# A change to a kernel

A Trainium2 kernel in raw Bass. Each change is traced through the code before it is run; then its result is given, and at the end why.

## The inputs

From the reference program:

~~~python
D_MODEL = 1024
BATCH = 1
SEQ = 512
DEPTH = 2
RET_HEADS = 4
RET_QK_DIM = D_MODEL // RET_HEADS
RET_V_DIM = 2 * RET_QK_DIM
RET_QK_W = RET_HEADS * RET_QK_DIM
RET_V_W = RET_HEADS * RET_V_DIM
RET_CHUNK = 128
ROPE_BASE = 10000.0
SB_HEADS = 16
SB_DIM = 64
SB_W = SB_HEADS * SB_DIM
SB_BLOCK = 128
D_FF = 4 * D_MODEL
N_MOD = 6
EPS = 1e-6
GN_EPS = 1e-5
IN_SPLITS = (RET_QK_W, RET_QK_W, RET_V_W, RET_V_W, SB_W, SB_W, SB_W, D_MODEL, D_MODEL)
IN_W = sum(IN_SPLITS)
kernel_name = "hybrid_retention_stickbreaking_gated_block"
_drawn_inputs = setup_inputs
def setup_inputs(seed: int = 0) -> dict:
    key = jax.random.key(seed)
    ks = jax.random.split(key, 16)
    f32 = jnp.float32
    def w(k, shape, fan_in):
        return jax.random.normal(k, shape, f32) * (fan_in ** -0.5)
    def gain(k, shape):
        return 1.0 + 0.02 * jax.random.normal(k, shape, f32)
    return {
        "x": jax.random.normal(ks[0], (BATCH, SEQ, D_MODEL), f32),
        "c": jax.random.normal(ks[1], (BATCH, D_MODEL), f32),
        "norm_mix_g": gain(ks[2], (DEPTH, D_MODEL)),
        "w_in": w(ks[3], (DEPTH, D_MODEL, IN_W), D_MODEL),
        "w_ret_out": w(ks[4], (DEPTH, RET_V_W, D_MODEL), RET_V_W),
        "w_sb_out": w(ks[5], (DEPTH, SB_W, D_MODEL), SB_W),
        "w_mix_out": w(ks[6], (DEPTH, D_MODEL, D_MODEL), D_MODEL),
        "norm_mlp_g": gain(ks[7], (DEPTH, D_MODEL)),
        "w_up": w(ks[8], (DEPTH, D_MODEL, D_FF), D_MODEL),
        "w_down": w(ks[9], (DEPTH, D_FF, D_MODEL), D_FF),
        "w_ada": w(ks[10], (DEPTH, D_MODEL, N_MOD * D_MODEL), D_MODEL),
        "b_ada": 0.02 * jax.random.normal(ks[11], (DEPTH, N_MOD * D_MODEL), f32),
        "final_g": gain(ks[12], (D_MODEL,)),
    }
def setup_inputs(seed=0):
    import zlib
    import numpy as np
    out = dict(_drawn_inputs(seed))
    spreads = {}
    factors = {'norm_mix_g': 3.283, 'norm_mlp_g': 2.876, 'final_g': 2.878}
    for name, (base, spread) in spreads.items():
        noise = np.random.default_rng([zlib.crc32(name.encode()), seed]).standard_normal(out[name].shape)
        drawn = base * np.exp(spread * noise) if base else spread * noise
        out[name] = __import__('jax').numpy.asarray(drawn.astype(out[name].dtype))
    for name, factor in factors.items():
        out[name] = (out[name] * factor).astype(out[name].dtype)
    return out
~~~

## The kernel

This version passes the check below. Parts that the changes do not touch are left out, as marked.

~~~python
import math
from contextlib import ExitStack
import numpy as np
import concourse.bass as bass
from concourse import mybir
P = 128
D = 1024
SEQ = 512
DEPTH = 2
KT = D // P
TB = SEQ // P
UNIT = 256
IN_W = 11264
RET_HEADS, RET_QK, RET_V = 4, 256, 512
SB_HEADS, SB_DIM = 16, 64
# ... lines 16 to 52 left out
HALF = SEQ // 2
HALVES = (slice(0, HALF), slice(HALF, SEQ))
# ... lines 55 to 64 left out
PAIRS = KT // 2
T1, T2, T3, T4 = range(4)
# ... lines 67 to 71 left out
    layer, at = divmod(2 * pair + unit, LAYER_UNITS)
# ... lines 73 to 77 left out
        at = head_unit % RET_UNITS if head_unit < 2 * RET_UNITS else 0
# ... lines 79 to 82 left out
        self.eng, self.sem, self.base, self.count = eng, sem, 0, 0
# ... lines 84 to 91 left out
def hybrid_trunk(nc, x, c, norm_mix_g, w_in, w_ret_out, w_sb_out, w_mix_out, norm_mlp_g,
# ... lines 93 to 98 left out
    with ctx:
        def sb(name, shape, dt=f32):
            return ctx.enter_context(nc.sbuf_tensor(name, shape, dt))
        def sem(name):
            return ctx.enter_context(nc.semaphore(name))
# ... lines 104 to 107 left out
        y_hi = sb("y_hi", [P, KT, SEQ], f32r)
        y_lo = sb("y_lo", [P, KT, SEQ], f32r)
        first_y = nc.alloc_sbuf_tensor_at("first_y", [P, 2, KT, SEQ], f32, offset=y_base)
        ya_base = nc.sbuf_base
        ya = sb("ya", [P, KT, SEQ])
# ... lines 113 to 126 left out
        t_hi = nc.alloc_sbuf_tensor_at("t_hi", [P, 4, PAIRS, HALF], f32r, offset=slab_base)
        t_lo = nc.alloc_sbuf_tensor_at("t_lo", [P, 4, PAIRS, HALF], f32r, offset=work_base + 4 * 2048)
        wx_hi = nc.alloc_sbuf_tensor_at("wx_hi", [P, 2, 3, PAIRS, P], f32r, offset=work_base + 4 * 6144)
        wx_lo = nc.alloc_sbuf_tensor_at("wx_lo", [P, 2, 3, PAIRS, P], f32r, offset=ya_base)
# ... lines 131 to 133 left out
        before = sb("before", [P, P + 1])
# ... lines 135 to 162 left out
        x_tok = ya[:, :, :].rearrange("p a b -> p (a b)").rearrange("p (t d) -> p t d", t=TB)
        qk = part(0, 4, SEQ)
        qk_hi = y_hi[:, 4:8, :]
        v_lo = y_lo[:, 4:8, :]
        g_ret = part(4096, TB, SEQ)
        p_ret = part(P_AT, CAUSAL)
        p_hi = y_hi[:, 4:8, :].rearrange("p a b -> p (a b)")[:, 0:CAUSAL]
# ... lines 170 to 178 left out
        ada_rows = sb("ada_rows", [P, UNIT])
        v_next, v_sb = (part(at, TB, UNIT) for at in (0, 5120))
        terms = part(6144, 2, CAUSAL)
        causal_t, carry_t = slab[:, 0:CAUSAL], slab[:, CAUSAL:2 * CAUSAL]
        logits = slab[:, 2 * CAUSAL:4 * CAUSAL].rearrange("p (a n) -> p a n", a=2)
        gate_t = part(8704, SEQ)
        sg = part(0, KT, SEQ)
        merged_t = part(4096, 2, SEQ)
        relu_t = part(0, 2, SEQ)
        u_t = part(1024, 2, SEQ)
# ... lines 189 to 196 stand in the diff
        proj = ctx.enter_context(nc.psum_tensor("proj", [P, 2, SEQ], f32))
        att = ctx.enter_context(nc.psum_tensor("att", [P, 6, SEQ], f32))
        att_flat = att[:, :, :].rearrange("p b n -> p (b n)")
        at_layer = (part(6144, 2, SEQ), part(7168, SEQ))
        at_mlp = (part(0, 2, SEQ), part(1024, SEQ))
        TAIL_BANKS = (4, 5)
        def chain_bank(q):
            return att[:, q % 2, 0:HALF]
# ... lines 205 to 211 stand in the diff
            return att[:, 2 + g % 2, 0:HALF]
        def tail_late(j):
            return att[:, TAIL_BANKS[j], 0:HALF]
        def turned_out(t, half):
            return att[:, (2, 0)[t - 1] + half, :] if t in (1, 2) else proj[:, half, :]
        def final_ms(t):
            return att[:, 4:6, 0:1] if t else att[:, 1, 0:2].rearrange("p (a b) -> p a b", b=1)
# ... lines 219 to 224 left out
        def v_of(t):
            return att[:, 4 + t, :] if t < 2 else proj[:, t - 2, :]
# ... lines 227 to 266 left out
            sem("gate_used"), sem("merged_sum"), sem("merged_half"), sem("merged_ready"))
        u_ready, u_half, u_split = sem("u_ready"), sem("u_half"), sem("u_split")
        y_turned, y_stored, y_stored_dve = (
            sem("y_turned"), sem("y_stored"), sem("y_stored_dve"))
        dve_own, act_own = sem("dve_own"), sem("act_own")
        h_summed, t_made, t_half, t_ready = sem("h_summed"), sem("t_made"), sem("t_half"), sem("t_ready")
# ... lines 273 to 280 stand in the diff
        win_v, wret_v, wsb_v, wmix_v, wup_v, wdown_v, wada_v = map(
            tiles, (w_in, w_ret_out, w_sb_out, w_mix_out, w_up, w_down, w_ada))
        block = ctx.enter_context(nc.Block())
        @block.sync
        def _(sp):
            bias_rows = b_ada.rearrange("l (n p) -> (l n) p", p=P)
# ... lines 287 to 349 left out
        @block.gpsimd
        def _(pool):
# ... lines 352 to 369 left out
            pool.memset(ya[:, :, :], 0.0).then_inc(ya_cleared, 1)
            counted = 0
            def seven_low(layer, unit):
# ... lines 373 to 375 left out
                for k in range(0, KT, 2):
                    ins = pool.tensor_tensor(w_lo[:, 2 * s, k:k + 2, :], w_raw[:, s, k:k + 2, 0:P],
                                             w_hi[:, 2 * s, k:k + 2, :], ALU.subtract)
                ins.then_inc(seven_lo, 1)
                pool.wait_ge(seven_hi, 5 * q + 2)
                for k in range(0, KT, 4):
                    ins = pool.tensor_tensor(w_lo[:, 2 * s + 1, k:k + 4:2, :], sums_31[:, 0, k // 2:k // 2 + 2, :],
                                             w_hi[:, 2 * s + 1, k:k + 4:2, :], ALU.subtract)
                ins.then_inc(seven_lo, 1)
                pool.wait_ge(seven_hi, 5 * q + 3)
                for i in range(0, PAIRS, 2):
                    ins = pool.tensor_tensor(wx_lo[:, s, 0, i:i + 2, :], sums_31[:, 1, i:i + 2, :],
                                             wx_hi[:, s, 0, i:i + 2, :], ALU.subtract)
                ins.then_inc(seven_lo, 1)
                pool.wait_ge(seven_hi, 5 * q + 5)
                for k in range(1, KT, 4):
                    ins = pool.tensor_tensor(w_lo[:, 2 * s + 1, k:k + 3:2, :], w_raw[:, s, k:k + 3:2, P:2 * P],
                                             w_hi[:, 2 * s + 1, k:k + 3:2, :], ALU.subtract)
                ins.then_inc(lo_ready, 4)
            for layer in range(DEPTH):
                for unit, j, ks in low_order(layer):
# ... lines 397 to 403 left out
                    for k in range(ks.start, ks.stop, 2):
                        ins = pool.tensor_tensor(w_lo[:, slot, k:k + 2, :], w_raw[:, s, k:k + 2, P * j:P * (j + 1)],
                                                 w_hi[:, slot, k:k + 2, :], ALU.subtract)
                    ins.then_inc(lo_ready, (ks.stop - ks.start) // KH)
        @block.scalar
        def _(act):
# ... lines 410 to 424 left out
            for k in range(KT):
                if k % 2:
                    act.wait_ge(x_turned, k + 1)
                    act.activation(x_T[:, k, :], att[:, k % 6, :], ACT.Copy).then_inc(x_ready, 1)
# ... lines 429 to 432 left out
            def split_weights(pair, unit, j, part_of=None):
# ... lines 434 to 437 left out
                ins = act.activation(w_hi[:, 2 * s + j, ks, :], w_raw[:, s, ks, P * j:P * (j + 1)], ACT.Copy)
                if part_of != 0:
                    ins.then_inc(hi_ready, 2)
            def split_half(pair, unit, j, kh):
# ... lines 442 to 444 left out
                act.activation(w_hi[:, 2 * s + j, ks, :], w_raw[:, s, ks, P * j:P * (j + 1)],
                               ACT.Copy).then_inc(hi_ready, 1)
            def seven_split(pair, unit, which):
# ... lines 448 to 450 left out
                if which == 0:
                    act.wait_ge(raw_in[s], 16 * (pair + unit // 2 + 1))
                    ins = act.activation(w_hi[:, slot, :, :], w_raw[:, s, :, 0:P], ACT.Copy)
                elif which == 1:
                    act.wait_ge(sums_made, 3 * q + 1)
                    ins = act.activation(w_hi[:, slot + 1, 0:KT:2, :], sums_31[:, 0, :, :], ACT.Copy)
                elif which == 2:
# ... lines 458 to 464 stand in the diff
            def products(pair, unit, j):
                act.wait_ge(proj_done, 2 * plain(pair, unit) + j + 1)
            def added(pair, unit, half):
                act.wait_ge(bank_free[half], plain(pair, unit) + 2)
            def root(n, t):
                rstd = rstd_of(t)
                act.wait_ge(ms_done, 2 * n + t + 1)
                own.link(act.activation(rstd, rstd, ACT.Ln, bias=eps_c[:, :]))
                act.activation(rstd, rstd, ACT.Exp, scale=-0.5).then_inc(rstd_ready, 1)
            def copy_rows(i):
                act.wait_ge(rows_done, i + 1)
                cols = P * FIRST_PIECES[i][2]
                act.activation(row_sum[:, i % 2, 0:cols], att[:, 4 + i % 2, 0:cols], ACT.Copy).then_inc(rows_copied, 1)
            def final_root(t):
                act.wait_ge(ms_done, 4 * DEPTH + t + 1)
                own.link(act.activation(final_ms(t), final_ms(t), ACT.Ln, bias=eps_c[:, :]))
                act.activation(ret_rstd[:, 2 * t:2 * t + 2].rearrange("p (a b) -> p a b", b=1), final_ms(t),
                               ACT.Exp, scale=-0.5).then_inc(rstd_ready, 1)
                act.wait_ge(rstd_ready, 4 * DEPTH + t + 1)
            def store_second(t, turned):
                act.wait_ge(y_turned, turned)
                act.activation(x_tok[:, t, SEQ:2 * SEQ], turned_out(t, 1), ACT.Copy,
                               scale=final_rstd(t)).then_inc(y_stored, 1)
# ... lines 488 to 500 left out
            def first_root():
                act.wait_ge(ms_done, 2)
                own.link(act.activation(att[:, 0, :], att[:, 0, :], ACT.Ln, bias=eps_c[:, :]))
                act.activation(att[:, 0, :], att[:, 0, :], ACT.Exp, scale=-0.5).then_inc(rstd_ready, 2)
            def first_high(k):
# ... lines 506 to 510 left out
                else:
                    act.activation(h_hi[:, k, :], x_rooted[:, k - 4, :], ACT.Identity,
                                   bias=n_shift[:, k:k + 1], scale=n_scale[:, k:k + 1]).then_inc(h_half, 2)
# ... lines 514 to 560 left out
            def copy_ada(layer, i, batch):
                act.wait_ge(ada_added, 6 * layer + 3 * i + batch + 1)
                act.activation(ada_rows[:, :], att[:, ADA_BANK, 0:UNIT], ACT.Copy).then_inc(ada_copied, 1)
# ... lines 564 to 567 left out
            for layer in range(DEPTH):
# ... lines 569 to 588 left out
                for i in range(RET_LOOPS):
                    pair = first + RET_PAIRS * i
                    for j in range(2):
# ... lines 592 to 608 left out
                        for n in range(2):
                            act.wait_ge(qk_rotated, 2 * head + n + 1)
                            act.activation(qk_hi[:, 2 * n:2 * n + 2, :], qk[:, 2 * n:2 * n + 2, :],
                                           ACT.Copy).then_inc(qk_half, 1)
# ... lines 613 to 618 left out
                        for t in (2, 3, 0, 1):
                            act.activation(v_hi[:, t, :], v_of(t), ACT.Copy).then_inc(v_half, 1)
                        for half in range(2):
                            split_weights(pair, u + 5, half)
                        for n, j in enumerate((0, 1, 3, 2)):
                            act.wait_ge(probs_made, 4 * head + n + 1)
                            act.activation(p_hi[:, OFF[j]:OFF[j] + WID[j]], p_ret[:, OFF[j]:OFF[j] + WID[j]],
                                           ACT.Copy).then_inc(probs_half, 1)
                        for n in range(4):
                            if n == 2:
                                act.preload_act_table_set(EXP_LN)
                                act.wait_ge(moments_ready, head + 1)
                                own.link(act.activation(ret_rstd[:, :], moments[:, :, 1], ACT.Ln, bias=gn_eps_c[:, :],
                                                        scale=1.0 / RET_V))
                                act.activation(ret_rstd[:, :], ret_rstd[:, :], ACT.Exp,
                                               scale=-0.5).then_inc(ret_rstd_ready, 1)
                            unit, half = u + 4 + n // 2, n % 2
                            products(pair, unit, half)
                            act.activation(g_ret[:, n, :], proj[:, half, :], ACT.Sigmoid).then_inc(sig_ready, 1)
# ... lines 638 to 645 left out
                def store_k(pair, unit, half):
                    products(pair, unit, half)
                    act.activation(k_hi[:, half, :], proj[:, half, :], ACT.Copy).then_inc(k_half, 1)
                def store_q(pair, unit, half):
                    products(pair, unit, half)
                    act.activation(q_hi[:, half, :], proj[:, half, :], ACT.Copy,
                                   scale=SB_DIM ** -0.5).then_inc(q_half, 1)
                    split_weights(pair, unit + 2, half)
                def store_v(pair, unit, half, to=v_next):
                    products(pair, unit, half)
                    act.activation(to[:, 2 * half:2 * half + 2, :],
                                   proj[:, half, :].rearrange("p (a n) -> p a n", a=2),
                                   ACT.Copy).then_inc(bank_free[half], 1)
                def gate(pair, unit, half, dst, done):
                    products(pair, unit, half)
                    sigmoid(dst, proj[:, half, :]).then_inc(done, 1)
                    split_weights(pair, unit + 2, half)
                def logs(n):
                    for a in range(2):
                        act.wait_ge(z_done, 2 * n + a + 1)
                        own.link(act.activation(terms[:, a, :], scores_of(a), ACT.Abs))
                        own.link(act.activation(terms[:, a, :], terms[:, a, :], ACT.Exp, scale=-1.0))
# ... lines 668 to 671 left out
                def head_pair_out(n, tile):
                    act.wait_ge(sb_done, n + 1)
                    act.activation(y_hi[:, tile, :], att[:, SB_OUT_BANK:SB_OUT_BANK + 1, :], ACT.Copy).then_inc(sb_half, 1)
# ... lines 675 to 686 left out
                def group(pair, g, at, last):
                    n = 8 * layer + 2 * g
                    logs(n)
                    for half in range(2):
                        act.wait_ge(gate_used, 8 * layer + 2 * g + half + 1)
                        products(pair, at, half)
                        act.activation(gate_t, proj[:, half, :], ACT.Sigmoid).then_inc(bank_free[half], 1)
# ... lines 694 to 712 left out
                    if last:
                        products(pair, at + 2, 0)
                        act.activation(sg[:, 2, :], proj[:, 0, :], ACT.Sigmoid).then_inc(bank_free[0], 1)
                        split_weights(pair, at + 4, 0)
                        products(pair, at + 2, 1)
                        act.activation(sg[:, 3, :], proj[:, 1, :], ACT.Sigmoid).then_inc(bank_free[1], 1)
# ... lines 719 to 739 left out
                for m in range(4):
                    for half in range(2):
                        act.wait_ge(merged_sum, KT * layer + 2 * m + half + 1)
                        act.activation(h_hi[:, 2 * m + half, :], merged_t[:, half, :], ACT.Copy).then_inc(merged_half, 1)
# ... lines 744 to 747 left out
                        split_weights(first, MIX + m + 2, half)
                        added(first, MIX + m, half)
                        square(2 * layer + 1, 2 * m + half, at_mlp)
                norm_tail(2 * layer + 1, first, MIX + 2, at_mlp)
                def split_t(which):
                    act.wait_ge(t_made, 4 * layer + which + 1)
                    act.activation(t_hi[:, which, :, :], t_sum[:, which, :, :], ACT.Copy).then_inc(t_half, 1)
# ... lines 755 to 764 stand in the diff
                        if m < 3:
                            seven_split(pair, at + 1, which)
                        elif which in (0, 4):
                            split_weights(pair, at + 1, which // 4)
                    if m == 0:
                        products(pair - 4, MLP + 7, 1)
                    else:
# ... lines 772 to 789 stand in the diff
                    high_u(f, 2 * m)
# ... lines 791 to 797 stand in the diff
                    for m in range(4):
                        if f >= FIRST_SEVEN:
                            up_seven(pair, f, m)
                            continue
                        for half in range(2):
                            k = 2 * m + half
                            products(pair, MLP + m, half)
                            act.activation(relu_t[:, half, :], proj[:, half, :], ACT.Relu).then_inc(bank_free[half], 1)
                            act.wait_ge(u_ready, KT * (4 * layer + f) + k + 1)
                            act.activation(y_hi[:, k, :], u_t[:, half, :], ACT.Copy).then_inc(u_half, 1)
                            split_weights(pair, MLP + m + 2, half)
                def down(pair, f, last):
                    for m in range(4 if not last else 2 if layer < DEPTH - 1 else 3):
                        for half in range(2):
# ... lines 812 to 816 left out
                            elif not last:
                                for which in ((0,), (1, 2, 3, 4))[half]:
                                    seven_split(pair + 4, MLP, which)
                                if f == FIRST_SEVEN - 1:
                                    for which in ((T1, T2), (T3, T4))[half]:
# ... lines 822 to 840 left out
        @block.tensor
        def _(pe):
# ... lines 843 to 882 left out
            def first_products(ks, js=(0, 1)):
                for j in js:
# ... lines 885 to 887 left out
                    for k in ks:
                        if j == js[0]:
                            pe.wait_ge(h_ready, 2 * (k + 1))
                        for m, (w, a) in enumerate(((w_hi, h_hi), (w_hi, h_lo), (w_lo, h_hi))):
                            last = pe.matmul(proj[:, j, :], w[:, j, k, :], a[:, k, :],
# ... lines 893 to 929 left out
            def turn_ada(layer, i, batch):
                pe.wait_ge(ada_copied, 6 * layer + 3 * i + batch + 1)
                for j in range(2):
                    last = pe.transpose(att[:, ADA_BANK, UNIT + P * j:UNIT + P * (j + 1)],
                                        ada_rows[:, P * j:P * (j + 1)], ident[:, :])
# ... lines 935 to 1076 left out
            def normed_unit(n, pair, unit, buffers):
                for t in range(2):
                    k0 = 0
                    for step in (1, 1, 1, 1, 1, 1, 1, 1) if t == 0 else (1, 1, 1, 1, 4):
                        for j in range(2):
# ... lines 1082 to 1085 left out
                            for k in range(k0, k0 + step):
                                if j == 0:
                                    pe.wait_ge(h_ready, NORM_STEPS * n + KT * t + k + 1)
                                for m, (w, a) in enumerate(((w_hi, h_hi), (w_hi, h_lo), (w_lo, h_hi))):
                                    last = pe.matmul(proj[:, j, HALVES[t]], w[:, slot, k, :], a[:, k, HALVES[t]],
# ... lines 1091 to 1096 left out
            for layer in range(DEPTH):
                first = layer * LAYER_PAIRS
                for i in range(RET_LOOPS):
# ... lines 1100 to 1151 left out
                    first_unit(pair, 12, y_hi, y_lo, gated_ready, (4, 4))
                    for m in range(1, 4):
                        whole_unit(pair, 12 + m, y_hi, y_lo)
# ... lines 1155 to 1215 left out
                for m in range(6):
                    hi, lo, unit = (y_hi, y_lo, SB_OUT + m) if m < 4 else (h_hi, h_lo, SB_OUT + m)
# ... lines 1218 to 1222 left out
                def half_product(n, w, at, rows, bank, begins, ends):
                    for i in range(PAIRS):
                        for j, (b, a) in enumerate(((0, 0), (0, 1), (1, 0))):
                            last = pe.matmul(bank, w[b][at(i)], rows[a](i), start=begins and i == j == 0,
                                             stop=ends and i == PAIRS - 1 and j == 2, skip_group_check=True)
                    last.then_inc(made[n], 1)
                wx, wide, t = (wx_hi, wx_lo), (w_hi, w_lo), (t_hi, t_lo)
                def h_block(odd, tokens):
                    return [lambda i, h=h: h[:, 2 * i + odd, HALVES[tokens]] for h in (h_hi, h_lo)]
                def t_block(which):
                    return [lambda i, x=x: x[:, which, i, :] for x in t]
                def in_slot(slot, odd):
                    return lambda i: (slice(None), slot, 2 * i + odd, slice(None))
                def in_extra(s, n):
                    return lambda i: (slice(None), s, n, i, slice(None))
                def fourth(pair, f, m):
                    q, s = seven(layer, f, m), m % 2
                    pe.wait_ge(lo_ready, 8 * pair + 4 * (MLP + m) + 4 + LO_CREDIT)
                    pe.wait_ge(joined_22, q + 1)
                    half_product(4, wide, in_slot(2 * s + 1, 1), t_block(T4), chain_bank(q), False, True)
# ... lines 1243 to 1256 stand in the diff
                    pe.wait_ge(sums_lo, q + 1)
                    pe.wait_ge(first_copied, q + 1)
# ... lines 1259 to 1266 stand in the diff
                def quarter(pair, f):
                    for m in range(4):
                        if m == f == 0:
                            normed_unit(2 * layer + 1, pair, MLP, at_mlp)
                        elif f < FIRST_SEVEN:
                            whole_unit(pair, MLP + m, h_hi, h_lo)
                        else:
                            up_seven(pair, f, m)
                    for m in range(4 if f < QUARTERS - 1 else 2 if layer < DEPTH - 1 else 3):
                        for half in range(2):
                            begins = m == half == 0
                            half_unit(pair, MLP + 4 + m, half, y_hi, y_lo,
                                      (lambda k: pe.wait_ge(u_split, KT * (4 * layer + f) + k + 1)) if begins else None,
# ... lines 1280 to 1283 left out
                if layer < DEPTH - 1:
                    tail_units(2 * layer + 2, first + 4 * (QUARTERS - 1), MLP + 6, y_hi, y_lo, at_layer)
                else:
                    final_unit(first + 4 * (QUARTERS - 1), MLP + 7, y_hi, y_lo, at_layer)
# ... lines 1288 to 1299 left out
        @block.vector
        def _(dve):
# ... lines 1302 to 1316 left out
            dve.tensor_tensor(c_act[:, :], c_act[:, :], vecs[:, 0, :], ALU.mult).then_inc(c_ready, 1)
            def add_square(n, k, buffers):
                if 1 <= k <= KT - 2:
# ... lines 1320 to 1323 left out
                    dve.tensor_tensor(sq_sum, sq[:, 0, :] if k == 1 else sq_sum, sq[:, k % 2, :],
                                      ALU.add).then_inc(sq_used, 2 if k in (1, 6) else 1)
            def add_last_square(n, t, buffers):
# ... lines 1327 to 1329 left out
                dve.tensor_tensor(sq_sum, sq_sum, buffers[0][:, 0, HALVES[t]], ALU.add).then_inc(sq_used, 1)
# ... lines 1331 to 1333 left out
            def weigh_rows(acc, raw, done):
                own.link(dve.tensor_scalar(acc, raw[:, 0, :], c_act[:, 0:1], None, ALU.mult))
                for k in range(1, KT):
                    ins = dve.scalar_tensor_tensor(acc, raw[:, k, :], c_act[:, k:k + 1], acc, ALU.mult, ALU.add)
# ... lines 1338 to 1348 left out
            def take_first(i):
# ... lines 1350 to 1352 left out
                if which == 0:
                    ins = dve.tensor_tensor(n_shift[:, cols], att[:, 1, cols], mod[:, cols], ALU.add)
                else:
                    scale = slice(KT + tile, KT + tile + n)
                    own.link(dve.scalar_tensor_tensor(mod[:, scale], att[:, 1, scale], 1.0, mod[:, scale], ALU.add, ALU.add))
                    ins = dve.tensor_tensor(n_scale[:, cols], mod[:, scale], vecs[:, 1, cols], ALU.mult)
                ins.then_inc(first_taken, 1)
                dve.wait_ge(first_taken, i + 1)
            def first_scale(k):
# ... lines 1362 to 1365 left out
                dve.scalar_tensor_tensor(att[:, 2 + k % 2, :], x_T[:, k, :], n_scale[:, k:k + 1], att[:, 0, :],
                                         ALU.mult, ALU.mult).then_inc(x_normed, 2)
            def first_low(k):
                dve.wait_ge(h_half, 2 * (k + 1))
                dve.scalar_tensor_tensor(h_lo[:, k, :], att[:, 2 + k % 2, :], n_shift[:, k:k + 1], h_hi[:, k, :],
                                         ALU.add, ALU.subtract).then_inc(h_ready, 2)
            def first_rooted(k):
                dve.tensor_tensor(x_rooted[:, k - 4, :], x_T[:, k, :], att[:, 0, :], ALU.mult).then_inc(x_normed, 2)
            def first_whole(k):
                if k >= 6:
                    dve.wait_ge(h_ready, 2 * (k - 1))
                own.mark(dve.tensor_scalar(att[:, 2 + k % 2, :], x_rooted[:, k - 4, :], n_scale[:, k:k + 1],
                                           n_shift[:, k:k + 1], ALU.mult, ALU.add))
            def first_rest(k):
                own.settle()
                dve.wait_ge(h_half, 2 * (k + 1))
                dve.tensor_tensor(h_lo[:, k, :], att[:, 2 + k % 2, :], h_hi[:, k, :], ALU.subtract).then_inc(h_ready, 2)
# ... lines 1383 to 1401 left out
            def scale_and_shift(layer, which):
# ... lines 1403 to 1405 left out
                own.mark(dve.scalar_tensor_tensor(n_scale[:, ds(KT * n, KT)], mod[:, ds(shift + KT, KT)], 1.0,
                                                  gain[:, ds(layer * KT, KT)], ALU.add, ALU.mult))
# ... lines 1408 to 1411 left out
            def take_ada(layer, i, batch):
# ... lines 1413 to 1417 left out
                ins = dve.tensor_tensor(cols, cols, turned, ALU.add)
# ... lines 1419 to 1430 left out
            def add_tail(n, j, t, pair, unit, gate_col):
# ... lines 1432 to 1435 left out
                else:
                    products(pair, unit, j)
                    dve.scalar_tensor_tensor(x, tail_late(j), gate, x, ALU.mult, ALU.add).then_inc(tail_added, 1)
            def scale_step(n, g):
# ... lines 1440 to 1444 left out
                dve.scalar_tensor_tensor(scaled(g), x_T[:, k, HALVES[t]], n_scale[:, ds(KT * n + k, 1)],
                                         rstd_of(t), ALU.mult, ALU.mult).then_inc(x_normed, 1)
            def low_step(n, g):
                k, t = g % KT, g // KT
                dve.wait_ge(h_half, NORM_STEPS * n + g + 1)
                dve.scalar_tensor_tensor(h_lo[:, k, HALVES[t]], scaled(g), n_shift[:, ds(KT * n + k, 1)],
                                         h_hi[:, k, HALVES[t]], ALU.add, ALU.subtract).then_inc(h_ready, 1)
            def add_part_square(n, k, t, buffers):
# ... lines 1453 to 1455 left out
                dve.tensor_tensor(sq_sum, sq_sum, buffers[0][:, k % 2, HALVES[t]], ALU.add).then_inc(sq_used, 1)
# ... lines 1457 to 1501 left out
            def apply_gain(k, cols):
                dve.tensor_scalar(y_T[:, k, cols], x_T[:, k, cols], vecs[:, 5, k:k + 1], None,
                                  ALU.mult).then_inc(x_normed, 1)
            def store_first(t, turned):
                dve.wait_ge(y_turned, turned)
                dve.tensor_scalar(x_tok[:, t, 0:SEQ], turned_out(t, 0), final_rstd(t), None,
                                  ALU.mult).then_inc(y_stored_dve, 1)
# ... lines 1509 to 1530 left out
            for layer in range(DEPTH):
                first = layer * LAYER_PAIRS
                dve.sem_inc(ada_summed, ADA_CREDIT)
                for i in range(RET_LOOPS):
                    pair = first + RET_PAIRS * i
                    for h in range(2):
# ... lines 1537 to 1543 left out
                        for n in range(2):
# ... lines 1545 to 1555 left out
                            dve.tensor_tensor(b, b, rot_too, ALU.add).then_inc(qk_rotated, 1)
# ... lines 1557 to 1559 left out
                        for n in range(2):
                            dve.wait_ge(qk_half, 2 * head + n + 1)
                            dve.tensor_tensor(qk_lo[:, 2 * n:2 * n + 2, :], qk[:, 2 * n:2 * n + 2, :],
                                              qk_hi[:, 2 * n:2 * n + 2, :], ALU.subtract).then_inc(qk_ready, 1)
# ... lines 1564 to 1570 left out
                        for j in (0, 1, 3, 2):
                            dve.tensor_tensor(p_ret[:, OFF[j]:OFF[j] + WID[j]], att_flat[:, OFF[j]:OFF[j] + WID[j]],
                                              decay_t[:, 0:WID[j]], ALU.mult).then_inc(probs_made, 1)
# ... lines 1574 to 1594 left out
                        own.mark(dve.tensor_tensor(mean_diff[:, :], stats[:, :, 1], stats[:, :, 4], ALU.subtract))
                        own.mark(dve.tensor_tensor(moments[:, :, 0], stats[:, :, 1], stats[:, :, 4], ALU.add))
                        own.link(dve.tensor_tensor(moments[:, :, 1], stats[:, :, 2], stats[:, :, 5], ALU.add))
                        own.link(dve.scalar_tensor_tensor(mean_diff[:, :], mean_diff[:, :], RET_V / 4.0,
                                                          mean_diff[:, :], ALU.mult, ALU.mult))
                        own.link(dve.tensor_scalar(moments[:, :, 0], moments[:, :, 0], 0.5, None, ALU.mult))
                        dve.tensor_tensor(moments[:, :, 1], moments[:, :, 1], mean_diff[:, :],
                                          ALU.add).then_inc(moments_ready, 1)
                        dve.wait_ge(ret_rstd_ready, head + 1)
                        for t in range(TB):
                            dve.tensor_scalar(qk[:, t, :], att[:, RET_BANKS[t], :], moments[:, t, 0:1],
                                              ret_rstd[:, t:t + 1], ALU.subtract, ALU.mult).then_inc(ret_normed, 1)
# ... lines 1607 to 1610 left out
                        for e in range(4):
# ... lines 1612 to 1615 left out
                            own.link(dve.tensor_tensor(gated_t, g_ret[:, e, :], att[:, TURNED_BANKS[e], :], ALU.mult))
                            own.link(dve.tensor_copy(y_hi[:, 4 * h + e, :], gated_t))
                            dve.tensor_tensor(y_lo[:, 4 * h + e, :], gated_t, y_hi[:, 4 * h + e, :],
                                              ALU.subtract).then_inc(ret_gated, 1)
                            dve.wait_ge(ret_gated, 4 * head + e + 1)
                    for m in range(4):
                        for half in range(2):
                            products(pair, 12 + m, half)
                            k = 2 * m + half
                            free(dve.tensor_tensor(ya[:, k, :], ya[:, k, :], proj[:, half, :], ALU.add), half)
# ... lines 1626 to 1636 left out
                def log_weights(n, a):
                    dve.wait_ge(log_ready, 2 * n + a + 1)
                    own.link(dve.scalar_tensor_tensor(terms[:, a, :], scores_of(a), 0.0, terms[:, a, :],
                                                      ALU.max, ALU.add))
                    own.link(dve.tensor_tensor_scan(logits[:, a, ::-1], carry_t[:, ::-1], terms[:, a, ::-1],
                                                    0.0, ALU.mult, ALU.add))
                    dve.tensor_tensor(logits[:, a, :], scores_of(a), logits[:, a, :],
                                      ALU.subtract).then_inc(logits_ready, 1)
# ... lines 1645 to 1647 left out
                def low_output(n, tile):
                    dve.wait_ge(sb_half, n + 1)
                    dve.tensor_tensor(y_lo[:, tile, :], att[:, SB_OUT_BANK:SB_OUT_BANK + 1, :], y_hi[:, tile, :],
                                      ALU.subtract).then_inc(sb_ready, 1)
                def low_k(n):
                    dve.wait_ge(k_half, n + 1)
                    free(dve.tensor_tensor(k_lo[:, n % 2, :], proj[:, n % 2, :], k_hi[:, n % 2, :],
                                           ALU.subtract), n % 2)
                def low_q(n):
                    dve.wait_ge(q_half, n + 1)
                    free(dve.scalar_tensor_tensor(q_lo[:, n % 2, :], proj[:, n % 2, :], SB_DIM ** -0.5,
                                                  q_hi[:, n % 2, :], ALU.mult, ALU.subtract), n % 2)
# ... lines 1660 to 1672 left out
                def group(pair, g, at, last):
                    n = 8 * layer + 2 * g
                    for half in range(2):
                        log_weights(n, half)
                        taken(pair, at, half)
                        dve.tensor_tensor(ya[:, ds(2 * g + half, 1), :], ya[:, ds(2 * g + half, 1), :],
                                          gate_t.rearrange("p (a n) -> p a n", a=1), ALU.mult).then_inc(gate_used, 1)
# ... lines 1680 to 1701 left out
                for m in range(6):
                    for half in range(2):
                        k = 2 * (m % 4) + half
                        if m < 4:
                            products(first, SB_OUT + m, half)
                            free(dve.tensor_tensor(merged_t[:, half, :], proj[:, half, :], sg[:, k, :], ALU.mult), half)
                            taken(first, SB_OUT + m, half)
                            dve.tensor_tensor(merged_t[:, half, :], merged_t[:, half, :], ya[:, k, :],
                                              ALU.add).then_inc(merged_sum, 1)
                            dve.wait_ge(merged_half, KT * layer + k + 1)
                            dve.tensor_tensor(h_lo[:, k, :], merged_t[:, half, :], h_hi[:, k, :],
                                              ALU.subtract).then_inc(merged_ready, 1)
# ... lines 1714 to 1717 left out
                def sum_h(i):
                    dve.tensor_tensor(ya[:, 2 * i:2 * i + 2, :], h_hi[:, 2 * i:2 * i + 2, :], h_lo[:, 2 * i:2 * i + 2, :],
                                      ALU.add).then_inc(h_summed, 1)
                def sum_t(which):
                    b11, b12, b21, b22 = (ya[:, odd:KT:2, HALVES[tokens]] for odd in range(2) for tokens in range(2))
                    t = [t_sum[:, n, :, :] for n in range(4)]
                    if which == T1:
                        dve.wait_ge(h_summed, PAIRS * (layer + 1))
                        ins = dve.tensor_tensor(t[T1], b11, b12, ALU.subtract)
                    elif which == T2:
                        dve.wait_ge(t_made, 4 * layer + 1)
                        ins = dve.tensor_tensor(t[T2], b22, t[T1], ALU.add)
                    elif which == T3:
                        ins = dve.tensor_tensor(t[T3], b22, b12, ALU.subtract)
                    else:
                        dve.wait_ge(t_made, 4 * layer + 2)
                        ins = dve.tensor_tensor(t[T4], t[T2], b21, ALU.subtract)
                    ins.then_inc(t_made, 1)
                def low_t(which):
                    dve.wait_ge(t_half, 4 * layer + which + 1)
                    dve.tensor_tensor(t_lo[:, which, :, :], t_sum[:, which, :, :], t_hi[:, which, :, :],
                                      ALU.subtract).then_inc(t_ready, 1)
                def sum_weights(pair, f, m):
                    q, s, block = seven(layer, f, m), m % 2, raw_block(m % 2)
                    dve.wait_ge(raw_in[s], 16 * (pair + (MLP + m) // 2 + 1))
                    if q > 0:
                        dve.wait_ge(seven_lo, 3 * q)
# ... lines 1745 to 1774 stand in the diff
                        join_22(q - 1)
                        low_u(f, 2 * m - 2)
                    if m < 3:
                        sum_weights(pair, f, m + 1)
                        low_sums(f, m + 1)
                    if m > 0:
# ... lines 1781 to 1797 stand in the diff
                        square_second(q)
                        low_u(f, 2 * m + 1)
                def quarter(pair, f, last):
                    for m in range(4):
                        if f >= FIRST_SEVEN:
                            up_seven(pair, f, m)
                            continue
                        for half in range(2):
# ... lines 1806 to 1808 left out
                            dve.tensor_tensor(u_t[:, half, :], relu_t[:, half, :], relu_t[:, half, :],
                                              ALU.mult).then_inc(u_ready, 1)
                            dve.wait_ge(u_half, n + 1)
                            dve.tensor_tensor(y_lo[:, k, :], u_t[:, half, :], y_hi[:, k, :],
                                              ALU.subtract).then_inc(u_split, 1)
                    for m in range(4 if not last else 2 if layer < DEPTH - 1 else 3):
                        for half in range(2):
# ... lines 1816 to 1819 left out
                            if f == FIRST_SEVEN - 1:
                                for i in ((0, 1), (2, 3))[half] if m == 0 else ():
                                    sum_h(i)
                                for which in ((T1, T2), (T3, T4))[half] if m == 1 else ():
# ... lines 1824 to 1828 left out
                            if f == FIRST_SEVEN - 1 and k in (5, 6):
                                for which in ((T1, T2), (T3, T4))[k - 5]:
                                    low_t(which)
                            if last and layer < DEPTH - 1:
                                dve.memset(ya[:, 2 * k, :], 0.0)
                                dve.memset(ya[:, 2 * k + 1, :], 0.0)
# ... lines 1835 to 1869 left out
~~~

## The check

Each version is built for the chip and then run in the instruction-level simulator with its race detector on. The run must end, and the outputs must be finite and agree with the reference within bounds. A version can fail by a data race, a semaphore race, a deadlock, NaN or inf, wrong values, a read of memory that it has not written, or a refusal by the build. The simulator fills memory that was never written with NaN and refuses most reads of bytes that still belong to an earlier tile. The race detector takes semaphore waits and drains, with what follows from them, as order. Queue order serves between TensorE's matmuls and transposes, except in the row-tile case below; on another engine it does not order a compute instruction's write after an earlier compute instruction's read, whatever the distance. It also counts as data races, when nothing orders them, two engines on one PSUM bank and 32-partition quadrant, reads included; two matmuls from different row tiles of one tiling mode into one bank and quadrant; and two Pool instructions in which different Q7 cores both read or both write the same 16 partitions, the cores being counted from each operand's start partition. A wait on an engine's compute instruction covers its earlier compute instructions. Most reads of SBUF or PSUM bytes last written under another tensor's name are refused, padding included.

## Change 1, to the kernel above

~~~diff
--- before.py
+++ after.py
@@ -189,8 +189,7 @@
         y_T = part(2048, KT, SEQ)
         t_sum = part(2048, 4, PAIRS, HALF)
         sums_31 = slab[:, 4 * PAIRS * HALF:4 * PAIRS * HALF + 2 * PAIRS * P].rearrange("p (a i n) -> p a i n", a=2, i=PAIRS)
-        sums_24 = ya[:, 6:8, :].rearrange("p a n -> p (a n)").rearrange("p (a i n) -> p a i n", a=2, i=PAIRS)
-        fifth = ada_rows
+        fifth = relu_t[:, 1, 0:HALF]
         def raw_block(s):
             return w_raw[:, s, :, :].rearrange("p k n -> p (k n)").rearrange("p (i q n) -> p q i n", i=PAIRS, q=4)
         A11, A21, A12, A22 = range(4)
@@ -205,7 +204,11 @@
         def second_bank(q):
             return att[:, 2 + q % 2, 0:HALF]
         def fifth_bank(q):
-            return att[:, 4 + q % 2, 0:HALF]
+            return att[:, 2 + q % 2, HALF:SEQ]
+        def u_bank(k):
+            return att[:, 4 + k % 2, :]
+        def sums_24(m):
+            return (att[:, 4:6, :] if m == 0 else proj[:, :, :]).rearrange("p a (i n) -> p a i n", i=PAIRS)
         def rstd_of(t):
             return att[:, t, 0:HALF]
         def scaled(g):
@@ -273,8 +276,7 @@
         sums_made, seven_hi, seven_lo, sums_lo = (
             sem("sums_made"), sem("seven_hi"), sem("seven_lo"), sem("sums_lo"))
         made = [None] + [sem(f"made{n}") for n in range(1, 8)]
-        first_copied, sixth_copied, fifth_copied, chain_copied = (
-            sem("first_copied"), sem("sixth_copied"), sem("fifth_copied"), sem("chain_copied"))
+        first_copied, sixth_copied, fifth_copied = sem("first_copied"), sem("sixth_copied"), sem("fifth_copied")
         joined_11, joined_12, joined_22 = sem("joined_11"), sem("joined_12"), sem("joined_22")
         def tiles(w):
             return w.rearrange("l (k p) n -> p l k n", p=P)
@@ -458,7 +460,7 @@
                     ins = act.activation(wx_hi[:, s, 0, :, :], sums_31[:, 1, :, :], ACT.Copy)
                 elif which == 3:
                     act.wait_ge(sums_made, 3 * q + 3)
-                    ins = act.activation(wx_hi[:, s, 1:3, :, :], sums_24, ACT.Copy)
+                    ins = act.activation(wx_hi[:, s, 1:3, :, :], sums_24(m), ACT.Copy)
                 else:
                     ins = act.activation(w_hi[:, slot + 1, 1:KT:2, :], w_raw[:, s, 1:KT:2, P:2 * P], ACT.Copy)
                 ins.then_inc(seven_hi, 1)
@@ -755,10 +757,7 @@
                 def high_u(f, k):
                     n = KT * (4 * layer + f) + k
                     act.wait_ge(u_ready, n + 1)
-                    act.activation(y_hi[:, k, :], u_t[:, k % 2, :], ACT.Copy).then_inc(u_half, 1)
-                def take_chain(q):
-                    act.wait_ge(made[4], q + 1)
-                    act.activation(relu_t[:, 1, 0:HALF], chain_bank(q), ACT.Copy).then_inc(chain_copied, 1)
+                    act.activation(y_hi[:, k, :], u_bank(k), ACT.Copy).then_inc(u_half, 1)
                 def up_seven(pair, f, m):
                     q, at = seven(layer, f, m), MLP + m
                     def ahead(which):
@@ -772,18 +771,22 @@
                         act.wait_ge(made[7], q)
                     ahead(0)
                     act.wait_ge(made[1], q + 1)
+                    if m > 0:
+                        act.wait_ge(joined_11, q)
                     act.activation(relu_t[:, 0, 0:HALF], chain_bank(q), ACT.Copy).then_inc(first_copied, 1)
                     ahead(1)
                     act.wait_ge(made[5], q + 1)
                     if m > 0:
                         act.wait_ge(joined_22, q)
-                    act.activation(fifth[:, :], fifth_bank(q), ACT.Copy).then_inc(fifth_copied, 1)
+                    act.activation(fifth, fifth_bank(q), ACT.Copy).then_inc(fifth_copied, 1)
                     ahead(2)
                     ahead(3)
                     if m > 0:
-                        take_chain(q - 1)
+                        act.wait_ge(made[4], q)
                     ahead(4)
                     act.wait_ge(made[6], q + 1)
+                    if m > 0:
+                        act.wait_ge(joined_12, q)
                     act.activation(relu_t[:, 0, HALF:SEQ], chain_bank(q), ACT.Copy).then_inc(sixth_copied, 1)
                     if m > 0:
                         high_u(f, 2 * m - 1)
@@ -791,7 +794,7 @@
                     if m == 3:
                         act.wait_ge(made[7], q + 1)
                         split_weights(pair, at + 2, 0)
-                        take_chain(q)
+                        act.wait_ge(made[4], q + 1)
                         high_u(f, 2 * m + 1)
                         split_weights(pair, at + 2, 1)
                 def up(pair, f):
@@ -1243,14 +1246,12 @@
                 def up_seven(pair, f, m):
                     q, s = seven(layer, f, m), m % 2
                     pe.wait_ge(seven_lo, 3 * q + 1)
-                    if q >= 2:
-                        pe.wait_ge(chain_copied, q - 1)
+                    if m >= 2:
+                        pe.wait_ge(u_ready, KT * (4 * layer + f) + 2 * m - 2)
                     half_product(1, wide, in_slot(2 * s, 0), h_block(0, 0), chain_bank(q), True, False)
                     if f == FIRST_SEVEN and m == 0:
                         pe.wait_ge(t_ready, 4 * layer + 4)
                     pe.wait_ge(seven_lo, 3 * q + 3)
-                    if q >= 2:
-                        pe.wait_ge(joined_12, q - 1)
                     half_product(5, wx, in_extra(s, 0), t_block(T1), fifth_bank(q), True, False)
                     if m > 0:
                         fourth(pair, f, m - 1)
@@ -1259,8 +1260,6 @@
                     half_product(6, wx, in_extra(s, 1), t_block(T2), chain_bank(q), False, False)
                     pe.wait_ge(fifth_copied, q + 1)
                     half_product(3, wx, in_extra(s, 2), h_block(1, 1), fifth_bank(q), False, True)
-                    if q >= 2:
-                        pe.wait_ge(joined_11, q - 1)
                     half_product(2, wide, in_slot(2 * s, 1), h_block(1, 0), second_bank(q), True, True)
                     pe.wait_ge(sixth_copied, q + 1)
                     half_product(7, wide, in_slot(2 * s + 1, 0), t_block(T3), chain_bank(q), False, False)
@@ -1745,30 +1744,30 @@
                     dve.tensor_tensor(sums_31, block[:, A21:A21 + 1, :, :].to_broadcast([P, 2, PAIRS, P]),
                                       block[:, A11:A22 + 1:3, :, :], ALU.add).then_inc(sums_made, 1)
                     dve.wait_ge(sums_made, 3 * q + 1)
-                    dve.scalar_tensor_tensor(sums_24[:, 0, :, :], block[:, A11, :, :], -1.0, sums_31[:, 1, :, :],
+                    dve.scalar_tensor_tensor(sums_24(m)[:, 0, :, :], block[:, A11, :, :], -1.0, sums_31[:, 1, :, :],
                                              ALU.mult, ALU.subtract).then_inc(sums_made, 1)
                     dve.wait_ge(sums_made, 3 * q + 2)
-                    dve.tensor_tensor(sums_24[:, 1, :, :], block[:, A12, :, :], sums_24[:, 0, :, :],
+                    dve.tensor_tensor(sums_24(m)[:, 1, :, :], block[:, A12, :, :], sums_24(m)[:, 0, :, :],
                                       ALU.subtract).then_inc(sums_made, 1)
                 def low_sums(f, m):
                     q, s = seven(layer, f, m), m % 2
                     dve.wait_ge(seven_hi, 5 * q + 4)
-                    dve.tensor_tensor(wx_lo[:, s, 1:3, :, :], sums_24, wx_hi[:, s, 1:3, :, :],
+                    dve.tensor_tensor(wx_lo[:, s, 1:3, :, :], sums_24(m), wx_hi[:, s, 1:3, :, :],
                                       ALU.subtract).then_inc(sums_lo, 1)
                 def low_u(f, k):
                     dve.wait_ge(u_half, KT * (4 * layer + f) + k + 1)
-                    dve.tensor_tensor(y_lo[:, k, :], u_t[:, k % 2, :], y_hi[:, k, :], ALU.subtract).then_inc(u_split, 1)
-                def square_u(j, bound):
-                    dve.scalar_tensor_tensor(u_t[:, j, :], relu_t[:, j, :], 0.0, relu_t[:, j, :], bound,
+                    dve.tensor_tensor(y_lo[:, k, :], u_bank(k), y_hi[:, k, :], ALU.subtract).then_inc(u_split, 1)
+                def square_u(j, bank, bound):
+                    dve.scalar_tensor_tensor(u_bank(j), att[:, bank, :], 0.0, att[:, bank, :], bound,
                                              ALU.mult).then_inc(u_ready, 1)
                 def join_22(q):
                     dve.wait_ge(made[7], q + 1)
                     dve.wait_ge(fifth_copied, q + 1)
-                    dve.tensor_tensor(relu_t[:, 1, HALF:SEQ], fifth[:, :], chain_bank(q), ALU.add).then_inc(joined_22, 1)
+                    dve.tensor_tensor(att[:, q % 2, HALF:SEQ], fifth, chain_bank(q), ALU.add).then_inc(joined_22, 1)
                 def square_second(q):
-                    dve.wait_ge(chain_copied, q + 1)
+                    dve.wait_ge(made[4], q + 1)
                     dve.wait_ge(joined_22, q + 1)
-                    square_u(1, ALU.min)
+                    square_u(1, q % 2, ALU.min)
                 def up_seven(pair, f, m):
                     q = seven(layer, f, m)
                     if m > 0:
@@ -1781,17 +1780,17 @@
                         square_second(q - 1)
                     dve.wait_ge(made[3], q + 1)
                     dve.wait_ge(sixth_copied, q + 1)
-                    dve.tensor_tensor(relu_t[:, 0, HALF:SEQ], relu_t[:, 0, HALF:SEQ], fifth_bank(q),
+                    dve.tensor_tensor(fifth_bank(q), relu_t[:, 0, HALF:SEQ], fifth_bank(q),
                                       ALU.add).then_inc(joined_12, 1)
                     if m > 0:
                         low_u(f, 2 * m - 1)
                     dve.wait_ge(made[2], q + 1)
                     dve.wait_ge(first_copied, q + 1)
-                    dve.tensor_tensor(relu_t[:, 0, 0:HALF], relu_t[:, 0, 0:HALF], second_bank(q),
+                    dve.tensor_tensor(second_bank(q), relu_t[:, 0, 0:HALF], second_bank(q),
                                       ALU.add).then_inc(joined_11, 1)
                     dve.wait_ge(joined_12, q + 1)
                     dve.wait_ge(joined_11, q + 1)
-                    square_u(0, ALU.max)
+                    square_u(0, 2 + q % 2, ALU.max)
                     if m == 3:
                         join_22(q)
                         low_u(f, 2 * m)
~~~

### Trace

1. The diff, hunk by hunk.
- `sums_24` leaves `ya`. `fifth` moves from `ada_rows` to `relu_t[:, 1, 0:HALF]`.
- `fifth_bank(q)` moves from att bank 4+q%2 to the upper half of bank 2+q%2. `u_bank(k)` is bank 4+k%2. `sums_24(m)` is att banks 4:6 for m=0, else both proj banks.
- `chain_copied` is removed.
- ScalarE: `seven_split` reads `sums_24(m)`, `high_u` reads `u_bank(k)`, and `take_chain` becomes a bare wait on `made[4]`. Waits on `joined_11`, `joined_22` (kept) and `joined_12` stand before the three copies.
- TensorE: product 1 waits `u_ready` for m>=2. The waits on `joined_12` and `joined_11` are removed.
- VectorE: `sums_24(m)` is written in PSUM. The joins write PSUM, and `square_u` reads one att bank twice and writes `u_bank(j)`.

2. Shapes. `att[:, 4:6, :]` holds 2 x 512 fp32, viewed as [P, 2, 4, 128], which matches the old `sums_24`. `fifth` is 256 columns, as the old `ada_rows`. `u_bank` is 512 columns, one full bank. The shapes agree.

3. Does the `fifth` move overwrite live bytes? In the seven path, `relu_t[:, 0, 0:HALF]` holds product 1, `relu_t[:, 0, HALF:SEQ]` the sum of products 1 and 6, and `relu_t[:, 1, 0:HALF]` now product 5. The join of block 22 goes to `att[:, q % 2, HALF:SEQ]`, so nothing else needs row 1. For m > 0 ScalarE waits `joined_22 >= q` before it rewrites `fifth`, and at m=0 the previous quarter's down units, gated by `u_split`, stand between. That closes it.

4. Are the ScalarE copies ordered after the joins that read them? At m=1, q=1, the copy of product 1 waits `joined_11 >= 1`, which the join at q=0 gives. The copy of product 6 waits `joined_12 >= 1`, likewise from q=0. At m=0 the previous quarter's down units, gated by `u_split`, stand between. These waits need only VectorE work of the earlier trip, so no cycle comes from them.

5. Chain bank reuse. At m=2, q=2, product 1 starts in bank 0 and waits `u_ready >= 2` above the quarter's base. Count 1 is `square_u(0, ...)` of m=0 and count 2 is `square_second(0)`, issued by VectorE in its m=1 trip after `made[4] >= 1`. TensorE makes product 4 of q=0 inside its own m=1 trip. At m=3 the wait is for 4, that is `square_second(1)`, issued in VectorE's m=2 trip. Both are reachable, and they order the read of bank q%2 before the new write. No deadlock appears.

6. `sums_24(m)` in PSUM. The third sum reads `block[:, A12, :, :]` from SBUF and one PSUM operand, and writes fp32. The ScalarE read waits `sums_made >= 3q+3`, and `low_sums` waits `seven_hi >= 5q+4`. For m=1 to 3 the slot is proj. TensorE has no plain units in the seven up trips, and its first down unit follows `sums_lo >= q+1` for m=3. The proj evacuation of the previous down runs on VectorE through lines left out. For m=0, banks 4 and 5 are filled during the previous down. What `ADA_BANK` equals is left out, so that overlap stays undecided.

7. Does sharing a bank between `second_bank` and `fifth_bank` break accumulation? The TensorE order is 1, 5, (4 of the last trip), 6, 3, 2, 7. Product 5 starts in columns 256 to 511 of bank 2+q%2 and product 3 adds there with start False. Product 2 then starts with start True in columns 0 to 255. By the Trainium skill's page on PSUM, a first matmul clears only written bits over the bank, and the data of 5 and 3 stays. No later matmul adds into the upper half before the next start. The numbers survive.

8. Does another engine touch that bank while TensorE writes it? Take q=0, m=0, bank 2. ScalarE copies `fifth_bank(0)` after `made[5] >= 1`, and TensorE waits `fifth_copied >= 1` before product 3, so that read is ordered. Then TensorE issues
`half_product(3, wx, in_extra(s, 2), h_block(1, 1), fifth_bank(q), False, True)`
`half_product(2, wide, in_slot(2 * s, 1), h_block(1, 0), second_bank(q), True, True)`
with nothing between them. VectorE does
`dve.wait_ge(made[3], q + 1)`
`dve.wait_ge(sixth_copied, q + 1)`
`dve.tensor_tensor(fifth_bank(q), relu_t[:, 0, HALF:SEQ], fifth_bank(q), ALU.add)`.
`made[3]` rises with the last matmul of product 3. `sixth_copied` follows `made[6]`, and product 6 precedes 3. Neither covers product 2, which is later on the queue.

9. Could some other wait put product 2 before the join? VectorE's `made[2] >= q+1` stands after this join. `made[7]` for this q is waited on only in `join_22(q)`, later still. In the other direction, the TensorE waits near product 2 are `fifth_copied >= q+1`, before product 3, and `sixth_copied >= q+1`, which follows product 2, and neither says anything of `joined_12` at q+1. So the VectorE read and write of bank 2, columns 256 to 511, and the TensorE writes of bank 2, columns 0 to 255, have no order between them, over all 128 partitions. The Trainium skill's page on PSUM gives the rule by bank and quadrant and says disjoint columns still collide. Before the change the operand lay in bank 4+q%2, apart from product 2's bank. The same pair recurs at q=1 in bank 3 and on every later trip.

10. Operands of `square_u`. `att[:, bank, :]` is given as both tensor inputs of one `scalar_tensor_tensor`, so both come from PSUM. The Trainium skill's page on PSUM allows one, and says that the second reads as zeros with no error. The old code read `relu_t` in SBUF for both. This is a second fault: u would come out as zero, or a build check might refuse it. No printed line shows such a check. Among the other new VectorE forms, `low_u`, `low_sums`, `join_22`, `joined_12` and `joined_11` each have one PSUM and one SBUF input, and are legal.

11. `join_22(q)` writes the upper half of bank q%2 after `made[7] >= q+1`. Product 4 into that bank waits `joined_22 >= q+1`, so that pair is ordered. `square_second` then waits `made[4]`.

12. Ranking. The unordered bank sharing of step 8 is present on every schedule and is met at the first seven-product trip, before the first `square_u`. The two-PSUM-input square would give wrong values after it, or a refusal at build time if the builder tests for it. The forecast is a data race on PSUM bank 2 between product 2 and the join of block 12, with a build refusal as the main alternative.

Verdict before the run: it fails with a data race (chance of passing: 3 in 100).

### Result

The version was refused by the build.

~~~text
AssertionError: scalar_tensor_tensor: in0 and in1 cannot both be in PSUM; an instruction reads at most one non-scalar input from PSUM (copy one to SBUF first)
  line 1842, in _: quarter(first + 4 * f, f, False)
  line 1802, in quarter: up_seven(pair, f, m)
  line 1793, in up_seven: square_u(0, 2 + q % 2, ALU.max)
  line 1761, in square_u: dve.scalar_tensor_tensor(u_bank(j), att[:, bank, :], 0.0, att[:, bank, :], bound,
~~~

## Trying a fix

Step 10 found this: `square_u(0, 2 + q % 2, ALU.max)` at line 1793 gives line 1761 `att[:, bank, :]` as both `in0` and `in1`. `square_second` repeats it. One input needs SBUF staging; step 8's product 2 also needs a wait on `joined_12`.

~~~diff
--- before.py
+++ after.py
@@ -1261,4 +1261,5 @@
                     pe.wait_ge(fifth_copied, q + 1)
                     half_product(3, wx, in_extra(s, 2), h_block(1, 1), fifth_bank(q), False, True)
+                    pe.wait_ge(joined_12, q + 1)
                     half_product(2, wide, in_slot(2 * s, 1), h_block(1, 0), second_bank(q), True, True)
                     pe.wait_ge(sixth_copied, q + 1)
@@ -1759,6 +1760,6 @@
                     dve.tensor_tensor(y_lo[:, k, :], u_bank(k), y_hi[:, k, :], ALU.subtract).then_inc(u_split, 1)
                 def square_u(j, bank, bound):
-                    dve.scalar_tensor_tensor(u_bank(j), att[:, bank, :], 0.0, att[:, bank, :], bound,
-                                             ALU.mult).then_inc(u_ready, 1)
+                    own.link(dve.tensor_scalar(u_t[:, j, :], att[:, bank, :], 0.0, None, bound))
+                    dve.tensor_tensor(u_bank(j), u_t[:, j, :], att[:, bank, :], ALU.mult).then_inc(u_ready, 1)
                 def join_22(q):
                     dve.wait_ge(made[7], q + 1)
~~~

The multiply now reads `u_t` from SBUF and one PSUM bank, with `own.link` between write and read. Product 2 starts only after the block 12 join has left its bank, and that join needs only products 3 and 6, so no cycle is expected. The main risks are left-out uses of banks 4 and 5 or `proj` beside `sums_24(m)`, and the left-out meaning of `m` in `seven_split`. These weigh moderately. Chance of passing: 72 in 100.

The patched version passed the check.

The pass confirms both hunks together; neither was run alone, nor was the version on a chip. The patch cures the fault and keeps the change's PSUM joins, for one more VectorE instruction per square and no overlap of product 2 with the join. Moving the join behind VectorE's `made[2]` wait would serve too, in place of the new TensorE wait. The body of `own.link` is left out; that it orders the write of `u_t` before its read is inferred from its use and from the pass. The forecast's "needs only products 3 and 6" is false: from the second trip on, `join_22(q - 1)` and `square_second(q - 1)`, queued earlier, wait for `made[7]` and `made[4]` at q. TensorE raises both counts before product 2, so they close no cycle.

## Why change 1 failed

The case turns on the limit of one tensor input from PSUM per VectorE instruction, given on the Trainium skill's PSUM page. The immediate 0.0 does not count. Before change 1 both factors were `relu_t[:, j, :]`, filled by ScalarE copies and VectorE joins, so no square took an input from PSUM.

On a chip. The build refuses this version, so no program exists and nothing reaches a chip.

The trace in hindsight. Step 12 went wrong. Step 10 had quoted the one-input rule, then said that u "would come out as zero, or a build check might refuse it". Step 12 ranked it below the race because the race is met "before the first `square_u`". That compares moments of a run, while this illegal operand was judged when the instruction was emitted, before any run. The check lists "a refusal by the build" among the ways to fail, so the cited rule together with `att[:, bank, :]` given twice should have led the ranking.

Step 9 is also false where it says that `made[7]` for this q is waited on only in `join_22(q)`: ScalarE waits for it too, at m=3 by `act.wait_ge(made[7], q + 1)` and otherwise in the next trip. Those waits come after the copy that raises `sixth_copied`, so they do not order product 2 before the join.

The race of steps 8 and 9 follows from the printed lines, but the failing version could not show it, because nothing was built. The patched version does not have it: TensorE waits for `joined_12` at q + 1 before product 2.

Step 5's counts of `u_ready`, 2 at m=2 and 4 at m=3, hold.

To carry over. When a change moves VectorE operands from SBUF to PSUM, count the PSUM tensor inputs of each rewritten instruction, the same slice given twice included. Rank an operand that breaks a rule the build may check ahead of any race, since the build comes before any run.
